# A change to a kernel

A Trainium2 kernel in raw Bass. Each change is traced through the code before it is run; then its result is given, and at the end why.

## The inputs

From the reference program:

~~~python
D_MODEL = 1024
BATCH = 1
SEQ = 512
DEPTH = 1
DEC_BATCH = 8
DEC_SEQ = 16
PAST_LEN = 512
CHUNK = 64
Q_BLOCK = 128
HEAD_DIM = 64
A_HEADS = 8
A_KV_HEADS = 2
A_REP = A_HEADS // A_KV_HEADS
IDX_HEADS = 4
IDX_DIM = 64
TOPK_MAX = 256
B_HEADS = 8
N_BRANCH = 2
ROPE_THETA = 10000.0
N_EXPERTS = 16
N_GROUPS = 4
EXP_PER_GROUP = N_EXPERTS // N_GROUPS
TOP_K = 2
D_EXPERT = 512
RMS_EPS = 1e-6
A_WIDTH = A_HEADS * HEAD_DIM
B_WIDTH = B_HEADS * HEAD_DIM
IN_SIZES = (A_WIDTH, A_KV_HEADS * HEAD_DIM, A_KV_HEADS * HEAD_DIM, IDX_HEADS * IDX_DIM, IDX_DIM,
            IDX_HEADS, B_WIDTH, B_WIDTH, B_WIDTH, N_BRANCH * D_MODEL)
N_IN = sum(IN_SIZES)
kernel_name = "hybrid_dsa_stickbreak_moe_stream_step"
_drawn_inputs = setup_inputs
def setup_inputs(seed: int = 0) -> dict:
    key = jax.random.key(seed)
    ks = jax.random.split(key, 24)
    def nrm(k, shape, scale):
        return jax.random.normal(k, shape, jnp.float32) * scale
    return {
        "x_prompt": nrm(ks[0], (BATCH, SEQ, D_MODEL), 1.0),
        "x_sample": nrm(ks[1], (DEC_BATCH, DEC_SEQ, D_MODEL), 1.0),
        "cache_a_k": nrm(ks[2], (DEPTH, DEC_BATCH, PAST_LEN, A_KV_HEADS, HEAD_DIM), 1.0),
        "cache_a_v": nrm(ks[3], (DEPTH, DEC_BATCH, PAST_LEN, A_KV_HEADS, HEAD_DIM), 1.0),
        "cache_idx_k": nrm(ks[4], (DEPTH, DEC_BATCH, PAST_LEN, IDX_DIM), 1.0),
        "cache_b_k": nrm(ks[5], (DEPTH, DEC_BATCH, PAST_LEN, B_HEADS, HEAD_DIM), 1.0),
        "cache_b_v": nrm(ks[6], (DEPTH, DEC_BATCH, PAST_LEN, B_HEADS, HEAD_DIM), 1.0),
        "c_prompt": nrm(ks[7], (BATCH, D_MODEL), 1.0),
        "c_sample": nrm(ks[8], (DEC_BATCH, D_MODEL), 1.0),
        "norm1_g": 1.0 + nrm(ks[9], (DEPTH, D_MODEL), 0.02),
        "norm2_g": 1.0 + nrm(ks[10], (DEPTH, D_MODEL), 0.02),
        "w_ada": nrm(ks[11], (DEPTH, D_MODEL, 6 * D_MODEL), 0.5 * D_MODEL ** -0.5),
        "b_ada": nrm(ks[12], (DEPTH, 6 * D_MODEL), 0.01),
        "w_in": nrm(ks[13], (DEPTH, D_MODEL, N_IN), D_MODEL ** -0.5),
        "qn_g": 1.0 + nrm(ks[14], (DEPTH, HEAD_DIM), 0.02),
        "kn_g": 1.0 + nrm(ks[15], (DEPTH, HEAD_DIM), 0.02),
        "w_branch_a": nrm(ks[16], (DEPTH, A_WIDTH, D_MODEL), A_WIDTH ** -0.5),
        "w_branch_b": nrm(ks[17], (DEPTH, B_WIDTH, D_MODEL), B_WIDTH ** -0.5),
        "w_out": nrm(ks[18], (DEPTH, D_MODEL, D_MODEL), D_MODEL ** -0.5),
        "w_router": nrm(ks[19], (D_MODEL, N_EXPERTS), D_MODEL ** -0.5),
        "b_router": nrm(ks[20], (N_EXPERTS,), 0.01),
        "w_exp_gate": nrm(ks[21], (DEPTH, N_EXPERTS, D_MODEL, D_EXPERT), D_MODEL ** -0.5),
        "w_exp_up": nrm(ks[22], (DEPTH, N_EXPERTS, D_MODEL, D_EXPERT), D_MODEL ** -0.5),
        "w_exp_down": nrm(ks[23], (DEPTH, N_EXPERTS, D_EXPERT, D_MODEL), D_EXPERT ** -0.5),
    }
def setup_inputs(seed=0):
    import zlib
    import numpy as np
    out = dict(_drawn_inputs(seed))
    spreads = {}
    factors = {'norm1_g': 2.948, 'qn_g': 8.0, 'kn_g': 3.014}
    for name, (base, spread) in spreads.items():
        noise = np.random.default_rng([zlib.crc32(name.encode()), seed]).standard_normal(out[name].shape)
        drawn = base * np.exp(spread * noise) if base else spread * noise
        out[name] = __import__('jax').numpy.asarray(drawn.astype(out[name].dtype))
    for name, factor in factors.items():
        out[name] = (out[name] * factor).astype(out[name].dtype)
    return out
~~~

## The kernel

This version passes the check below. Parts that the changes do not touch are left out, as marked.

~~~python
from contextlib import ExitStack
import numpy as np
import concourse.bass as bass
from concourse import mybir
F32 = mybir.dt.float32
BF16 = mybir.dt.bfloat16
I32 = mybir.dt.int32
U32 = mybir.dt.uint32
ALU = mybir.AluOpType
ACT = mybir.ActivationFunctionType
X = mybir.AxisListType.X
P = 128
D = 1024
KD = D // P
SEQ = 512
DEC_B, DEC_S, PAST = 8, 16, 512
NT = SEQ // P + DEC_B * DEC_S // P
TOK = NT * P
SMP = NT - 1
HD = 64
# ... lines 21 to 24 left out
NE, NG, EPG = 16, 4, 4
# ... lines 26 to 35 left out
OUT_OF_REACH = -3.0e38
# ... lines 37 to 44 stand in the diff
SLAB = 4096
# ... lines 46 to 51 left out
O_OA = O_VA + 640
# ... lines 53 to 59 stand in the diff
O_ST = O_MB + 960
O_TMP = O_ST + 180
N_TMP = 9830
MEM = O_TMP + N_TMP
def host_constants():
    i = np.arange(P)
    ident = np.eye(P, dtype=np.float32)
    neg_tri = -(i[:, None] >= i[None, :]).astype(np.float32)
    neg_ones = -np.ones((P, P), np.float32)
    own = (i[:, None] // DEC_S) == (i[None, :] // DEC_S)
    own_batch = np.where(own, 0.0, OUT_OF_REACH).astype(np.float32)
# ... lines 71 to 89 stand in the diff
    cb[:, 256:384] = np.where((i[None, :] // CHUNK) <= (i[:, None] // CHUNK), 0.0, -BIG)
# ... lines 91 to 107 left out
def build(nc, a, o, scratch):
    ctx = ExitStack()
    with ctx:
        def sem(name):
            return ctx.enter_context(nc.semaphore(name))
        mem = ctx.enter_context(nc.sbuf_tensor("mem", [P, MEM], F32))
        ps = ctx.enter_context(nc.psum_tensor("ps", [P, 8 * 512], F32))
        def view(at, n, pat=None, **dims):
            v = mem[:, at:at + n]
            return v if pat is None else v.rearrange(pat, **dims)
        def bview(at, n, pat=None, **dims):
# ... lines 119 to 144 left out
        ident = view(O_CF, 128)
# ... lines 146 to 151 left out
        eps = view(O_CF + 544 + UNITS, 1)
# ... lines 153 to 162 stand in the diff
        before_b = bview(O_CB + 192, 128)
        ones_b = bview(O_CB + 256, 128)
        pick_b = bview(O_CB + 320, 1024, "p (b n) -> p b n", b=DEC_B)
# ... lines 166 to 169 left out
        st = O_ST
# ... lines 171 to 234 left out
        rt = O_TMP + 4096
# ... lines 236 to 260 left out
        in_job_w = view(O_TMP + 7168 + 5 * P + 15 * UNITS, 10 * UNITS, "p (c j) -> p c j", j=UNITS)
# ... lines 262 to 294 stand in the diff
            return ps[:, 512 * i:512 * i + n]
        xp = a["x_prompt"].rearrange("b s d -> (b s) d")
# ... lines 297 to 304 stand in the diff
        def out_rows(name, t):
# ... lines 306 to 309 left out
        def slab_moves(s, n):
# ... lines 311 to 329 left out
            if s[0] in ("ak", "av"):
                v = f.rearrange("p (b c n) -> p b c n", b=DEC_B, c=4)
                src = a["cache_a_k" if s[0] == "ak" else "cache_a_v"][0].rearrange("b (c p) h d -> b p c (h d)", p=P)
# ... lines 333 to 459 left out
        def result(eng, key):
            eng.wait_ge(full[place[key][0]], nfull[key])
            return bank(place[key][0])
        def was_read(eng, key):
            eng.wait_ge(free[place[key][0]], place[key][1] + 1)
# ... lines 465 to 474 stand in the diff
        ro_st = (ro_st0, ro_st1)
        act_did, dve_did, pool_did = sem("act_did"), sem("dve_did"), sem("pool_did")
        (rows_zero, m9_first, modT_ready, hT_act, hT_dve) = (
            sem(n) for n in "rows_zero m9_first modT_ready hT_act hT_dve".split())
        (s9_ready, s9T_ready, m9_raw, m9_ready, h_sums, h_ready, sq_ready, ss10_ready,
         rms10_ready, ro_ready, qibd_ready, relu_used, kbt_ready, vb_ready, mask_ready) = (
            sem(n) for n in "s9_ready s9T_ready m9_raw m9_ready h_sums h_ready sq_ready ss10_ready "
                            "rms10_ready ro_ready qibd_ready relu_used "
                            " kbt_ready vb_ready mask_ready".split())
        (qabd_ready, nmax_ready, exp_ready, prob_ready, pT_act, pT_dve, av_done) = (
            sem(n) for n in " qabd_ready nmax_ready exp_ready prob_ready pT_act pT_dve av_done".split())
        (qbbd_ready, z_full, l_ready, sp_ready, cum_full, att_ready, kcT_act, kcT_dve, bv_done, ob_ready, ob_full,
         zq_full, zq_ready) = (
            sem(n) for n in "qbbd_ready z_full l_ready sp_ready cum_full att_ready kcT_act kcT_dve bv_done ob_ready "
                            "ob_full zq_full zq_ready".split())
        (sg_ready, gb_ready, merged, merge_read, x1_ready, sum2_ready, h2_ready, h2T_ready, e_in, e_out,
         sel_ready, jobs_ready, slots_ready, wo_done) = (
# ... lines 492 to 499 stand in the diff
        gx_ld = [sem(f"gate_half_loaded{g}") for g in range(2)]
# ... lines 501 to 513 stand in the diff
                self.eng, self.s, self.n = eng, s, 0
# ... lines 515 to 517 left out
            def settle(self):
                self.eng.wait_ge(self.s, self.n)
        def two_banks(sl):
            return ps[:, 512 * sl:512 * sl + 1024].rearrange("p (g n) -> p g n", g=2)
        def bcast(v, shape, axis):
            return v.unsqueeze(axis).broadcast_to(shape)
# ... lines 524 to 541 left out
        def _(sp):
# ... lines 543 to 545 left out
            for n, s in enumerate(slabs):
                if n >= NSLAB:
                    sp.wait_ge(slab_used, n - NSLAB + 1)
                for dst, src in slab_moves(s, n):
                    sp.dma_start(dst, src).then_inc(slab_ld[n % NSLAB], 16)
                if s == ("b", XB - 1):
                    sp.wait_ge(av_done, NA)
                    for w, n_ in enumerate(("cache_b_k", "cache_b_v")):
                        sp.dma_start(xb[w], a[n_][0, XB].rearrange("(c p) h d -> p c (h d)", p=P)).then_inc(xb_ld, 16)
                if n == NSLAB + 1:
                    sp.dma_start(view(O_CB, NCB // 2), a["const_b"]).then_inc(cb_ld, 16)
                if s == ("brb",):
                    sp.wait_ge(bv_done, NB)
                    sp.wait_ge(rows_st, 160)
                    for g in range(2):
# ... lines 561 to 567 stand in the diff
                expert_part(0, w)
            expert_part(1, 0)
            sp.wait_ge(wo_done, 1)
# ... lines 571 to 573 left out
            sp.wait_ge(e_in, 1)
            expert_part(2, 1)
# ... lines 576 to 589 stand in the diff
            g = nc.gpsimd
            for n_, at in (("b_ada", 0), ("norm1_g", 48), ("norm2_g", 56)):
                row = a[n_].rearrange("a (r n) -> (a r) n", n=P)
                pool.dma_start(rows_t[at:at + row.shape[0]], row).then_inc(rows_ld, 16)
            pool.wait_ge(rows_zero, 1)
            for i, n_ in enumerate(("qn_g", "kn_g")):
                pool.dma_start(rows_t[64 + i:65 + i, 0:HD], a[n_]).then_inc(rows_ld, 16)
            pool.wait_ge(slab_ld[1], 16)
            pool.dma_start(rot, a["rotary"]).then_inc(rot_ld, 16)
            def second_scale(i):
# ... lines 600 to 603 left out
                g.tensor_tensor(m, m, g9[:, i - 8, :], ALU.mult).then_inc(m9_ready, 1)
            g.memset(zeros, 0.0).then_inc(zeros_ready, 1)
            for t in range(NT):
# ... lines 607 to 613 stand in the diff
                pool.dma_start(out_rows("av", t), va[:, t, :]).then_inc(rows_st, 16)
# ... lines 615 to 619 left out
            for j in range(4):
                pool.dma_start(dst[j], m9[32 * j:32 * j + NCOND, 0:4, :]).then_inc(mod_st, 16)
# ... lines 622 to 636 left out
            for i in range(16):
# ... lines 638 to 642 left out
                g.tensor_tensor(mergedT[:, m, 320 * h:320 * h + 320], gb[i % 2][0], gb[i % 2][1],
                                ALU.add).then_inc(merged, 1)
# ... lines 645 to 651 stand in the diff
            for t in range(NT):
                pool.wait_ge(h2_ready, 2 * t + 2)
                pool.dma_start(h2d[P * t:P * t + P, :], h2[t % 2]).then_inc(h2_st[t % 2], 16)
            for t in range(NT):
                pool.dma_start(yd[P * t:P * t + P, :], x1[:, t, :]).then_inc(x1_st, 16)
            pool.wait_ge(slots_ready, 1)
            pool.wait_ge(h2_st[0], 48)
            pool.wait_ge(h2_st[1], 32)
# ... lines 660 to 707 stand in the diff
            pool.wait_ge(kb_st[0], 48)
            pool.wait_ge(kb_st[1], 32)
        @block.scalar
        def _(act):
# ... lines 712 to 779 left out
            for m in range(4):
                for h in range(2):
                    r = result(act, ("qb", m, h))
                    read(("qb", m, h), s.activation(qbT[:, m, 320 * h:320 * h + 320], r[:, 0:320], ACT.Copy,
                                                    scale=HD ** -0.5))
# ... lines 785 to 789 left out
            for j in range(4):
                r = result(act, ("idxT", j))
# ... lines 792 to 798 stand in the diff
# ... lines 799 to 926 left out
            for t in range(NT + 1):
# ... lines 928 to 944 left out
                if t < NT:
# ... lines 946 to 948 left out
                    s.activation(rstd2[:, t:t + 1], ssum2[:, t:t + 1], ACT.Sqrt, scale=1.0 / D, bias=eps).then_inc(sum2_ready, 1)
# ... lines 950 to 952 left out
            act.wait_ge(entries_ready, 1)
            s.activation(at_pos, at_pos_b, ACT.Copy).then_inc(at_pos_ready, 1)
            act.wait_ge(unit_w_ready, 1)
# ... lines 956 to 976 stand in the diff
            v = nc.vector
            def step(ins):
                own(ins)
                own.settle()
# ... lines 981 to 1005 left out
            for half in range(2):
# ... lines 1007 to 1020 left out
                wide = [P, 4, DEC_B, DEC_S]
# ... lines 1022 to 1029 left out
            for t in range(NT):
                x_ = tok[:, t, 0:960].rearrange("p (h d) -> p h d", d=HD)
# ... lines 1032 to 1053 left out
            for h in range(IH):
                for par in range(2):
                    src = featT[HD * (h % 2):HD * (h % 2) + HD, 5 + h // 2, SEQ:TOK].rearrange(
# ... lines 1057 to 1123 left out
            def sample_query(n):
# ... lines 1125 to 1128 left out
                if n < 8:
                    dst = qa_bd[hs, :, HD * h + DEC_S * k:HD * h + DEC_S * k + DEC_S]
                    src = featT[hs, k, SEQ:TOK]
                else:
                    dst, src = qb_bd[hs, :, k, DEC_S * h:DEC_S * h + DEC_S], qbT[hs, k, SEQ:TOK]
# ... lines 1134 to 1291 left out
            lg, aff, bi, ing, bm, oh1, oh2, pr, sb, t1, t2 = (R3[k] for k in "lg aff bi ing bm oh1 oh2 pr sb t1 t2".split())
# ... lines 1293 to 1297 left out
            dve.wait_ge(e_out, 100)
# ... lines 1299 to 1307 stand in the diff
            own(v.tensor_tensor(R4["s"], b4[:, :, :, 2], b4[:, :, :, 3], ALU.min))
# ... lines 1309 to 1337 left out
            dve.wait_ge(h2_st[0], 48)
# ... lines 1339 to 1356 stand in the diff
            for i, oh in enumerate((oh1, oh2)):
                step(v.tensor_tensor(t2, sb, oh, ALU.mult))
                step(v.tensor_reduce(slotf[:, :, i], t2, X, ALU.add))
            entries, wide = slotf.rearrange("p t i -> p (t i)"), [P, 2 * NT, UNITS]
# ... lines 1361 to 1364 left out
            for i in range(2):
                own(v.tensor_tensor(in_job[:, :, i, :], in_job[:, :, 2, :], bcast(entry_part[i], wide, 2), ALU.mult))
# ... lines 1367 to 1385 stand in the diff
                own(v.tensor_tensor(ew[:, :, i], aw[i], rden, ALU.mult))
            own.settle()
# ... lines 1388 to 1400 stand in the diff
            v.tensor_copy(unit_w[:, 0:UNITS], r[:, 0:UNITS]).then_inc(unit_w_ready, 1)
# ... lines 1402 to 1425 stand in the diff
            def slab_wait(s):
# ... lines 1427 to 1433 left out
            def turn4(dst, blocks):
                for k, b in enumerate(blocks):
                    last = tr(dst[:, P * k:P * k + P], b, ident)
                return last
# ... lines 1438 to 1444 left out
            def ada(i, used=1):
                n = slab_wait(("ada", i))
                b = may_fill(("ada", i))
                for k in range(KD + 1):
                    for j in range(4):
                        w, x_ = ((s9T[:, k, :], slab_k[n][:, k, P * j:P * j + P]) if k < KD else
# ... lines 1451 to 1885 left out
            pe.wait_ge(jobs_ready, 1)
            def hold(sm, val):
# ... lines 1888 to 1936 stand in the diff
def _out_shapes():
    p, s = (1, 1, SEQ), (1, DEC_B, DEC_S)
# ... lines 1939 to 1942 left out
def kernel(**inputs):
    import concourse.bacc as bacc
    from concourse.bass_utils import run_bass_kernel_spmd
# ... lines 1946 to 1951 stand in the diff
        a[name] = nc.dram_tensor(f"in_{name}", arr.shape, mybir.dt.from_np(arr.dtype), kind="ExternalInput").ap()
    shapes = _out_shapes()
# ... lines 1954 to 1960 stand in the diff
    return (y[0:SEQ].reshape(1, SEQ, D), y[SEQ:TOK].reshape(DEC_B, DEC_S, D)) + \
        tuple(r.results[0][f"out_{i}"] for i in range(2, len(shapes)))
~~~

## The check

Each version is built for the chip and then run in the instruction-level simulator with its race detector on. The run must end, and the outputs must be finite and agree with the reference within bounds. A version can fail by a data race, a semaphore race, a deadlock, NaN or inf, wrong values, a read of memory that it has not written, or a refusal by the build. The simulator fills memory that was never written with NaN and refuses most reads of bytes that still belong to an earlier tile.

## Change 1, to the kernel above

~~~diff
--- before.py
+++ after.py
@@ -37,8 +37,13 @@
 TAKEN = -3.39e38
 TAKEN_BELOW = -3.2e38
 COL = dict(qa=0, kvq=512, kiwi=1024, qb=1092, kb=1604, vb=2116, gl=2628)
-UNIT = 64
-UNITS = NE + 2 * TOK // UNIT
+UNIT = 32
+NQ = P // UNIT
+UNITS = 2 * NE + 36
+PAIRS = UNITS // 2
+MOST = TOK // UNIT
+QUART = D // NQ
+ORDER = [EPG * (e % NG) + e // NG for e in range(NE)]
 HALF = D // 2
 NCOND = 1 + DEC_B
 EXP_LN_SET = 6
@@ -53,7 +58,7 @@
 O_OB = O_OA + 2560
 O_H = O_OB + 2560
 O_CF = O_H + 5120
-NCF = 5 * 128 + 16 + 16 + 2 * UNITS + 4 * NT + 4 + 16
+NCF = 5 * 128 + 16 + 16 + UNITS + 4 * NT + MOST + 4 + 16
 O_CB = O_CF + NCF
 NCB = 5 * 128 + 2 * 8 * 128
 O_MB = O_CB + NCB // 2
@@ -71,19 +76,21 @@
     cf = np.zeros((P, NCF), np.float32)
     cf[:, 0:512] = np.concatenate([ident, neg_tri, neg_ones, own_batch], 1)
     cf[:, 512:528] = np.arange(16)
-    cf[:, 528:544] = np.arange(16) // EPG
+    cf[:, 528:544] = np.arange(16) % NG
     cf[:, 544:544 + UNITS] = np.arange(UNITS)
     cf[:, 544 + UNITS] = EPS
     c = 545 + UNITS
     token = np.repeat(np.arange(TOK).reshape(NT, P).T, 2, axis=1)
-    cf[:, c:c + 2 * NT] = 128 * (token // 64)
-    cf[:, c + 2 * NT:c + 4 * NT] = 2 * (token % 64)
+    cf[:, c:c + 2 * NT] = 64 * NQ * (token // 64)
+    cf[:, c + 2 * NT:c + 4 * NT] = NQ * (token % 64)
     c += 4 * NT
-    cf[:, c:c + UNITS] = UNIT * (1 + np.arange(UNITS))
-    cf[:, c + UNITS] = 2 * (TOK + i % UNIT)
-    cf[:, c + UNITS + 1:c + UNITS + 1 + P] = np.arange(P) % UNIT
-    cf[:, c + UNITS + 1 + P] = i // UNIT
-    cf[:, c + UNITS + 2 + P:c + UNITS + 18 + P] = (i[:, None] % 32) == np.arange(16)
+    cf[:, c:c + MOST] = UNIT * (1 + np.arange(MOST))
+    c += MOST
+    for j in range(2):
+        cf[:, c + j] = NQ * (TOK + UNIT * j + i % UNIT)
+    cf[:, c + 2:c + 2 + P] = np.arange(P) % UNIT
+    cf[:, c + 2 + P] = i // UNIT
+    cf[:, c + 3 + P:c + 19 + P] = (i[:, None] % 32) == np.arange(16)
     cb = np.zeros((P, NCB), np.float32)
     cb[:, 0:128] = ident
     cb[:, 128:256] = np.where(i[:, None] < i[None, :], 0.0, -BIG)
@@ -153,10 +160,13 @@
         at = O_CF + 545 + UNITS
         entry_part = [view(at + 2 * NT * i, 2 * NT) for i in range(2)]
         at += 4 * NT
-        job_end, spare_row = view(at, UNITS), view(at + UNITS, 1)
-        iota_p = view(at + UNITS + 1, P)
-        row_half = view(at + UNITS + 1 + P, 1)
-        sum_groups = view(at + UNITS + 2 + P, 16)
+        job_end = view(at, MOST)
+        at += MOST
+        spare_row = [view(at + j, 1) for j in range(2)]
+        iota_p = view(at + 2, P)
+        row_quart = view(at + 2 + P, 1)
+        sum_groups = view(at + 3 + P, 16)
+        assert at + 19 + P == O_CB
         ident_b = bview(O_CB, 128)
         later_b = bview(O_CB + 64, 128)
         chunk_b = bview(O_CB + 128, 128)
@@ -262,33 +272,35 @@
         assert 7168 + 5 * P + 25 * UNITS <= N_TMP
         dest, slot_token = view(O_TMP + 1280, UNITS), view(O_TMP + 1280 + UNITS, UNITS)
         cond_f, cond_i = view(O_TMP + 1280 + 2 * UNITS, UNITS), view(O_TMP + 1280 + 3 * UNITS, UNITS).bitcast(I32)
-        g2_rows = view(O_TMP + 2048, HALF)
-        yw = view(O_TMP + 2688, HALF)
-        cond_row = view(O_TMP + 2048 + HALF, UNITS + TOK // UNIT + 2).bitcast(U32)
-        idx_g2 = view(O_TMP + 2048 + HALF + UNITS + TOK // UNIT + 2, 1).bitcast(U32)
+        assert 4 * UNITS <= 320
+        g2_rows = [view(O_TMP + 2048 + QUART * j, QUART) for j in range(2)]
+        tb = O_TMP + 2560
+        ids = view(tb, 6 * (PAIRS + 3), "p (r k j) -> p r k j", k=3, j=2).bitcast(U32)
+        tb += 6 * (PAIRS + 3)
+        idx_out = [view(tb + 2 * j, 2).bitcast(U32) for j in range(2)]
+        idx_in = [view(tb + 4 + j, 1).bitcast(U32) for j in range(2)]
+        unit_n, unit_0, pairs = view(tb + 6, NE).bitcast(I32), view(tb + 22, NE).bitcast(I32), view(tb + 38, 1).bitcast(I32)
+        unit_w = view(tb + 39, UNITS + MOST)
+        odd_i, odd_f, pairs_f = view(tb + 39 + UNITS + MOST, 1).bitcast(I32), view(tb + 40 + UNITS + MOST, 1), view(tb + 41 + UNITS + MOST, 1)
+        assert tb + 42 + UNITS + MOST <= O_TMP + 4096
         cnt = view(rt + 80, 16); nt = view(rt + 96, 16)
         ends = [view(rt + 128 + 16 * i, 16) for i in range(2)]; base = view(rt + 160, 16)
         brb = view(st, 16)
         sel_b = bview(rt + 290, 80, "p (t e) -> p t e", t=NT)
-        found = view(rt + 330, 2 * NT * UNITS, "p (c j) -> p c j", j=UNITS)
-        over = view(rt + 330, NE * 9, "p (e k) -> p e k", k=9)
-        assert rt + 330 + 2 * NT * UNITS <= O_TMP + 7168
-        ids = view(st, 2 * (UNITS + TOK // UNIT + 2), "p (j a) -> p j a", a=2).bitcast(U32)
-        unit_n = view(st + 96, NE).bitcast(I32)
-        unit_0 = view(st + 112, NE).bitcast(I32)
-        idx_in, idx_out = (view(st + 128 + i, 1).bitcast(U32) for i in range(2))
-        unit_w = view(st + 130, UNITS + TOK // UNIT)
-        assert 130 + UNITS + TOK // UNIT <= 180
+        over = view(rt + 330, NE * (MOST - 2), "p (e k) -> p e k", k=MOST - 2)
+        assert rt + 330 + NE * (MOST - 2) <= O_TMP + 7168
         mw_at = [SLAB * (slab_no[("bra",)] % NSLAB), SLAB * (slab_no[("brb",)] % NSLAB), O_QB, O_QB + SLAB,
                  SLAB * (slab_no[("wo", 0)] % NSLAB), SLAB * (slab_no[("wo", 1)] % NSLAB), O_F, O_QB + 2 * SLAB, O_TMP + N_TMP - SLAB]
         assert O_QB + 3 * SLAB <= 33792 and rt + 330 <= O_TMP + N_TMP - SLAB
         mw = [view(i, SLAB) for i in mw_at]
-        hx = view(O_TMP, HALF)
-        hxT = view(O_TMP + 512, HALF, "p (c r) -> p c r", r=P)
-        sil = [view(O_TMP + 1024 + 128 * i, 128) for i in range(2)]
-        hid = [view(O_TMP + 1280 + 128 * i, 128) for i in range(2)]
-        hidT = [view(O_TMP + 1536 + 128 * i, 128) for i in range(2)]
-        yj = view(33792, HALF)
+        hx = [view(O_TMP + QUART * j, QUART) for j in range(2)]
+        hx_any = view(O_TMP, 2 * QUART)
+        hx_turn = view(O_TMP + 512, QUART)
+        hxT = view(O_TMP + 768, QUART, "p (c r) -> p c r", r=P)
+        sil, hid = view(O_TMP + 1024, P), view(O_TMP + 1152, P)
+        hidT = view(O_TMP + 1600, P)
+        yj = [view(33792 + QUART * j, QUART) for j in range(2)]
+        yj_any, g2_any = view(33792, 2 * QUART), view(O_TMP + 2048, 2 * QUART)
         ysum = [view(1024 * t, 1024) for t in range(NT)]
         zeros = view(O_TMP + 8470, 1024)
         def bank(i, n=512):
@@ -297,8 +309,8 @@
         xs = a["x_sample"].rearrange("b s d -> (b s) d")
         w_in, w_ada = a["w_in"][0], a["w_ada"][0]
         modd, h2d, yd = scratch
-        h2_halves, y_halves = (r.rearrange("r (h n) -> (r h) n", h=2) for r in (h2d, yd))
-        mod_halves = modd.rearrange("c (h n) -> (c h) n", n=HALF)
+        h2_quarts, y_quarts = (r.rearrange("r (h n) -> (r h) n", h=NQ) for r in (h2d, yd))
+        mod_quarts = modd.rearrange("c (h n) -> (c h) n", n=QUART)
         rows2 = {n: (o[i].rearrange("l b s h d -> (l b s) (h d)"), o[j].rearrange("l b s h d -> (l b s) (h d)"))
                  for n, i, j in (("ak", 2, 7), ("av", 3, 8), ("bk", 5, 10), ("bv", 6, 11))}
         rows2["ix"] = (o[4].rearrange("l b s d -> (l b s) d"), o[9].rearrange("l b s d -> (l b s) d"))
@@ -465,10 +477,10 @@
         def read(key, ins):
             ins.then_inc(free[place[key][0]], 1)
         (c_ld, cb_ld, c9_ld, rows_ld, m9_st0, m9_st1, rot_ld, rows_st, kb_st0, kb_st1, bc2_ld,
-         x1_ld,  h2_st0, h2_st1, g2_ld, entries_ready,
+         x1_ld,  h2_st0, h2_st1, entries_ready,
          ro_st0, ro_st1) = (
             sem(n) for n in "c_ld cb_ld c9_ld rows_ld m9_st0 m9_st1 rot_ld rows_st kb_st0 kb_st1 bc2_ld "
-                            "x1_ld h2_st0 h2_st1 g2_ld entries_ready "
+                            "x1_ld h2_st0 h2_st1 entries_ready "
                             "ro_st0 ro_st1".split())
         m9_st, kb_st, h2_st = ((m9_st0, m9_st1), (kb_st0, kb_st1),
                                       (h2_st0, h2_st1))
@@ -492,8 +504,7 @@
             sem(n) for n in "sg_ready gb_ready merged merge_read x1_ready sum2_ready h2_ready h2T_ready e_in "
                             "e_out sel_ready jobs_ready slots_ready wo_done".split())
         later_ready = sem("later_ready")
-        yw_ready, yw_free = sem("yw_ready"), sem("yw_free")
-        mod_st, x1_st, idx_g2_ready, cond_ready = sem("mod_st"), sem("x1_st"), sem("idx_g2_ready"), sem("cond_ready")
+        mod_st, x1_st, idx_ready, cond_ready = sem("mod_st"), sem("x1_st"), sem("idx_ready"), sem("cond_ready")
         lgs_ready = sem("lgs_ready")
         weights_ready, at_pos_ready, unit_w_ready = (sem(n) for n in "weights_ready at_pos_ready unit_w_ready".split())
         xb_ld = sem("xb_ld")
@@ -501,13 +512,13 @@
         w_ld = [sem(f"expert_part_loaded{i}") for i in range(9)]
         gate_used, up_used, down_used = sem("gate_used"), sem("up_used"), sem("down_used")
         wr_ld, tables_zero = sem("wr_ld"), sem("tables_zero")
-        idx_in_ready, idx_out_ready, hx_ld, x_full, hxT_ready = (
-            sem(n) for n in "idx_in_ready idx_out_ready hx_ld x_full hxT_ready".split())
+        hx_ld, g2_ld, y_st = ([sem(f"{n}{j}") for j in range(2)] for n in ("rows_loaded", "scale_loaded", "rows_added"))
+        x_in, hx_ready, x_full, hxT_ready = (sem(n) for n in "x_in hx_ready x_full hxT_ready".split())
         gate_full, up_full, sil_done, hid_done, hT_full, hidT_done = (
-            [sem(f"{n}{i}") for i in range(2)] for n in "gate_full up_full sil_done hid_done hT_full hidT_done".split())
-        down_full, yj_ready, y_st = (sem(n) for n in "down_full yj_ready y_st".split())
-        held = {e: sem(f"held_{e}") for e in ("act", "dve", "pe", "pool")}
-        zeros_ready, zeros_st, y_all = sem("zeros_ready"), sem("zeros_st"), sem("y_all")
+            sem(n) for n in "gate_full up_full sil_done hid_done hT_full hidT_done".split())
+        down_full, y_go, yj_ready = (sem(n) for n in "down_full y_go yj_ready".split())
+        held = {e: sem(f"held_{e}") for e in ("act", "dve", "pe", "pool", "sp")}
+        zeros_ready = sem("zeros_ready")
         tile_ld = [sem(f"tile_loaded{t}") for t in range(NT)]
         class Own:
             def __init__(self, eng, s):
@@ -561,7 +572,7 @@
                         sp.dma_start(gx[g], by_k(w_in, COL["gl"] + D * g + 512, 512)).then_inc(gx_ld[g], 16)
             def expert_part(e, w):
                 k = 3 * (e % 3) + w
-                src = a[("w_exp_gate", "w_exp_up", "w_exp_down")[w]][0, e].rearrange("(k p) n -> p k n", p=P)
+                src = a[("w_exp_gate", "w_exp_up", "w_exp_down")[w]][0, ORDER[e]].rearrange("(k p) n -> p k n", p=P)
                 sp.dma_start(mw[k].rearrange("p (k n) -> p k n", k=4 if w == 2 else KD), src).then_inc(w_ld[k], 16)
             sp.wait_ge(merge_read, 1)
             for w in range(3):
@@ -576,14 +587,21 @@
             sp.wait_ge(slots_ready, 1)
             sp.wait_ge(h2_st[0], 48)
             sp.wait_ge(h2_st[1], 32)
-            sp.wait_ge(hx_ld, 16)
+            sp.wait_ge(hx_ld[0], 16)
             sp.wait_ge(unit_w_ready, 1)
             expert_part(2, 2)
             for e in range(3, NE):
                 for w, part_used in enumerate((gate_used, up_used, down_used)):
                     sp.wait_ge(part_used, e - 2)
                     expert_part(e, w)
-            sp.wait_ge(y_all, 1)
+            def hold(sm, val):
+                sp.wait_ge(sm, val)
+                sp.sem_inc(held["sp"], 1)
+            n = nc.sync.value_load(pairs[0:1, 0:1], min_val=1, max_val=PAIRS)
+            for j in range(2):
+                hold(y_st[j], n * 16 + 16)
+                hold(hx_ld[j], n * 16 + 48 - 16 * j)
+                hold(g2_ld[j], n * 16 + 16)
         @block.gpsimd
         def _(pool):
             own = Own(pool, pool_did)
@@ -607,7 +625,7 @@
                 pool.wait_ge(ro_ready, t + 1)
                 if t == 0:
                     pool.wait_ge(zeros_ready, 1)
-                    pool.dma_start(yd[TOK:TOK + UNIT, :], zeros[0:UNIT]).then_inc(zeros_st, 16)
+                    pool.dma_start(yd[TOK:TOK + 2 * UNIT, :], zeros[0:2 * UNIT]).then_inc(y_st[1], 16)
                 rs_ = ro[t % 2]
                 pool.dma_start(out_rows("ak", t), rs_[:, 512:640]).then_inc(ro_st[t % 2], 16)
                 pool.dma_start(out_rows("ix", t), rs_[:, 896:960]).then_inc(ro_st[t % 2], 16)
@@ -645,7 +663,7 @@
             pool.wait_ge(merge_read, 1)
             pool.dma_start(x1[:, 0:SMP, :], xp.rearrange("(t p) n -> p t n", p=P)).then_inc(x1_ld, 16)
             pool.dma_start(x1[:, SMP, :], xs).then_inc(x1_ld, 16)
-            pool.dma_start(brb, a["b_router"].unsqueeze(0).broadcast_to([P, NE])).then_inc(y_st, 16)
+            pool.dma_start(brb, a["b_router"].unsqueeze(0).broadcast_to([P, NE])).then_inc(y_st[0], 16)
             own(g.memset(wr, 0.0))
             own.settle()
             pool.dma_start(wr[:, :, 0:NE], a["w_router"].rearrange("(k p) n -> p k n", k=KD)).then_inc(wr_ld, 16)
@@ -660,48 +678,50 @@
             def hold(sm, v):
                 pool.wait_ge(sm, v)
                 pool.sem_inc(held["pool"], 1)
-            def gather(u, n):
-                g.tensor_copy(idx_in, ids[:, u, 0:1].rearrange("p j a -> p (j a)")).then_inc(idx_in_ready, 1)
-                hold(idx_in_ready, n)
-                pool.indirect_dma_start(hx, None, h2_halves,
-                                        bass.IndirectOffsetOnAxis(ap=idx_in, axis=0)).then_inc(hx_ld, 16)
-            def gather_scale(u, n):
-                g.tensor_copy(idx_g2, cond_row[:, u]).then_inc(idx_g2_ready, 1)
-                hold(idx_g2_ready, n)
-                pool.indirect_dma_start(g2_rows, None, mod_halves,
-                                        bass.IndirectOffsetOnAxis(ap=idx_g2, axis=0)).then_inc(g2_ld, 16)
-            gather(slice(0, 1), 1)
-            pool.wait_ge(x_full, 1)
-            gather(slice(1, 2), 2)
-            pool.sem_inc(yw_free, 1)
+            def gather(j, at):
+                pool.indirect_dma_start(hx[j], None, h2_quarts, bass.IndirectOffsetOnAxis(ap=at, axis=0)).then_inc(hx_ld[j], 16)
+            def gather_scale(j, at):
+                pool.indirect_dma_start(g2_rows[j], None, mod_quarts,
+                                        bass.IndirectOffsetOnAxis(ap=at, axis=0)).then_inc(g2_ld[j], 16)
+            gather(0, ids[:, 0, 0, 0:1])
+            gather(1, ids[:, 0, 0, 1:2])
+            for j in range(2):
+                pool.wait_ge(hx_ld[j], 16)
+                pool.sem_inc(x_in, 1)
+                pool.wait_ge(hx_ready, j + 1)
+                gather(j, ids[:, 1, 0, j:j + 1])
             pool.wait_ge(cond_ready, 1)
             pool.wait_ge(mod_st, 64)
             pool.wait_ge(m9_st[0], 64)
-            gather_scale(slice(0, 1), 1)
+            for j in range(2):
+                gather_scale(j, ids[:, 1, 1, j:j + 1])
+            pool.wait_ge(hx_ld[0], 32)
+            pool.sem_inc(x_in, 1)
+            pool.wait_ge(hx_ready, 3)
+            gather(0, ids[:, 2, 0, 0:1])
+            pool.wait_ge(hx_ld[1], 32)
+            pool.sem_inc(x_in, 1)
             pool.wait_ge(x1_st, 16 * NT)
-            pool.wait_ge(zeros_st, 16)
-            for e in range(NE):
-                n = g.value_load(unit_n[0:1, e:e + 1], min_val=1, max_val=TOK // UNIT)
-                at = g.value_load(unit_0[0:1, e:e + 1], min_val=0, max_val=UNITS - 1)
-                with pool.Fori(0, n) as i:
-                    u = at + i
-                    hold(x_full, u + 2)
-                    gather(bass.ds(u + 2, 1), u + 3)
-                    hold(y_st, u * 16 + 16)
-                    g.tensor_copy(idx_out, ids[:, bass.ds(u, 1), 1:2].rearrange("p j a -> p (j a)")).then_inc(idx_out_ready, 1)
-                    hold(yw_ready, u + 1)
-                    hold(g2_ld, u * 16 + 16)
-                    g.tensor_tensor(yj, yw, g2_rows, ALU.mult).then_inc(yj_ready, 1)
-                    hold(idx_out_ready, u + 1)
-                    hold(yj_ready, u + 1)
-                    pool.sem_inc(yw_free, 1)
-                    pool.indirect_dma_start(y_halves, bass.IndirectOffsetOnAxis(ap=idx_out, axis=0), yj, None,
-                                            compute_op=ALU.add).then_inc(y_st, 16)
-                    gather_scale(bass.ds(u + 1, 1), u + 2)
-            hold(y_st, (at + n) * 16 + 16)
-            hold(hx_ld, (at + n) * 16 + 32)
-            hold(g2_ld, (at + n) * 16 + 16)
-            pool.sem_inc(y_all, 1)
+            pool.wait_ge(y_st[0], 16)
+            pool.wait_ge(y_st[1], 16)
+            pool.wait_ge(jobs_ready, 1)
+            n = g.value_load(pairs[0:1, 0:1], min_val=1, max_val=PAIRS)
+            with pool.Fori(0, n) as i:
+                for j in range(2):
+                    hold(g2_ld[j], i * 16 + 16)
+                    hold(y_st[j], i * 16 + 16)
+                    pool.sem_inc(y_go, 1)
+                    g.tensor_copy(idx_out[j], ids[:, bass.ds(i + 2, 1), 1:3, j].rearrange("p r k -> p (r k)")).then_inc(idx_ready, 1)
+                    hold(hx_ready, i * 2 + j + 4)
+                    g.tensor_copy(idx_in[1 - j], ids[:, bass.ds(i + 2 + j, 1), 0, 1 - j]).then_inc(idx_ready, 1)
+                    hold(idx_ready, i * 4 + 2 * j + 2)
+                    gather(1 - j, idx_in[1 - j])
+                    hold(hx_ld[j], i * 16 + 48)
+                    pool.sem_inc(x_in, 1)
+                    hold(yj_ready, i * 2 + j + 3)
+                    pool.indirect_dma_start(y_quarts, bass.IndirectOffsetOnAxis(ap=idx_out[j][:, 1:2], axis=0), yj[j], None,
+                                            compute_op=ALU.add).then_inc(y_st[j], 16)
+                    gather_scale(j, idx_out[j][:, 0:1])
             pool.wait_ge(rows_st, 160)
             pool.wait_ge(ro_st[0], 96)
             pool.wait_ge(ro_st[1], 64)
@@ -792,7 +812,7 @@
                 read(("idxT", j), s.activation(idxT[:, j, :], r, ACT.Copy))
             act.wait_ge(ro_st[0], 96)
             act.wait_ge(ro_st[1], 64)
-            act.wait_ge(zeros_st, 16)
+            act.wait_ge(y_st[1], 16)
             for h in range(IH):
                 r = result(act, ("sdot", h))
                 read(("sdot", h), s.activation(relu[0][:, h, 0:PAST], r, ACT.Relu))
@@ -956,21 +976,26 @@
             def hold(sm, val):
                 act.wait_ge(sm, val)
                 act.sem_inc(held["act"], 1)
+            def copy_rows(at):
+                s.activation(hx_turn, hx_any[:, at], ACT.Copy).then_inc(hx_ready, 1)
+            act.wait_ge(x_in, 1)
+            copy_rows(slice(0, QUART))
+            act.wait_ge(x_in, 2)
+            act.wait_ge(x_full, 1)
+            copy_rows(slice(QUART, 2 * QUART))
+            act.wait_ge(jobs_ready, 1)
             for e in range(NE):
-                if e == 0:
-                    act.wait_ge(jobs_ready, 1)
-                n = s.value_load(unit_n[0:1, e:e + 1], min_val=1, max_val=TOK // UNIT)
+                n = s.value_load(unit_n[0:1, e:e + 1], min_val=2, max_val=MOST + 1)
                 at = s.value_load(unit_0[0:1, e:e + 1], min_val=0, max_val=UNITS - 1)
                 with act.Fori(0, n) as i:
                     u = at + i
-                    for c in range(2):
-                        hold(gate_full[c], u + 1)
-                        s.activation(sil[c], bank(1 + 2 * c, 128), ACT.Silu).then_inc(sil_done[c], 1)
-                    hold(down_full, u + 1)
-                    hold(yw_free, u + 1)
-                    s.activation(yw, bank(7), ACT.Copy, scale=unit_w[:, bass.ds(u, 1)]).then_inc(yw_ready, 1)
+                    hold(gate_full, u + 1)
+                    s.activation(sil, bank(1, P), ACT.Silu).then_inc(sil_done, 1)
+                    hold(x_in, u + 3)
+                    hold(x_full, u + 2)
+                    copy_rows(bass.ds((u & 1) * QUART, QUART))
                 act.sem_inc(gate_used, 1)
-                act.sem_inc(down_used, 1)
+            act.sem_inc(hx_ready, 1)
         @block.vector
         def _(dve):
             own = Own(dve, dve_did)
@@ -1299,9 +1324,9 @@
             step(v.tensor_reduce(rsm, aff, X, ALU.add))
             step(v.reciprocal(rrc, rsm))
             step(v.tensor_tensor(aff, aff, bcast(rrc, full3, 2), ALU.mult))
-            dve.wait_ge(y_st, 16)
+            dve.wait_ge(y_st[0], 16)
             step(v.tensor_tensor(bi, aff, bcast(brb, full3, 1), ALU.add))
-            b4 = bi.rearrange("p t (g e) -> p t g e", e=EPG)
+            b4 = bi.rearrange("p t (e g) -> p t g e", g=NG)
             own(v.tensor_tensor(R4["p"], b4[:, :, :, 0], b4[:, :, :, 1], ALU.max))
             own(v.tensor_tensor(R4["q"], b4[:, :, :, 0], b4[:, :, :, 1], ALU.min))
             own(v.tensor_tensor(R4["r"], b4[:, :, :, 2], b4[:, :, :, 3], ALU.max))
@@ -1339,18 +1364,15 @@
             dve.wait_ge(h2_st[1], 32)
             r = result(dve, "cnt")
             step(v.tensor_copy(cnt, r[:, 0:NE]))
-            wide = [P, NE, 9]
-            step(v.tensor_tensor(over, bcast(job_end[:, 0:9], wide, 1), bcast(cnt, wide, 2), ALU.is_lt))
+            wide = [P, NE, MOST - 2]
+            step(v.tensor_tensor(over, bcast(job_end[:, 1:MOST - 1], wide, 1), bcast(cnt, wide, 2), ALU.is_lt))
             step(v.tensor_reduce(nt, over, X, ALU.add))
-            step(v.tensor_scalar(nt, nt, 1.0, None, ALU.add))
+            step(v.tensor_scalar(nt, nt, 2.0, None, ALU.add))
             njobs = nt
             step(v.tensor_tensor_scan(ends[0], njobs, njobs, 0.0, ALU.add, ALU.max))
             end = ends[0]
             step(v.tensor_tensor(base, end, njobs, ALU.subtract))
-            own(v.tensor_copy(unit_n, njobs))
             own(v.tensor_copy(unit_0, base))
-            own.settle()
-            dve.sem_inc(jobs_ready, 1)
             step(v.tensor_scalar(base, base, float(UNIT), None, ALU.mult))
             r = result(dve, "pre")
             step(v.tensor_tensor(sb, r[:, 0:NT * NE].rearrange("p (t e) -> p t e", t=NT), bcast(base, full3, 1), ALU.add))
@@ -1367,19 +1389,32 @@
             own(v.tensor_tensor(at_pos_b, bcast(iota_p, [P, 2 * NT, P], 1), bcast(entry_pos, [P, 2 * NT, P], 2), ALU.is_equal))
             own.settle()
             dve.sem_inc(entries_ready, 1)
+            own(v.memset(ids, 0))
+            step(v.tensor_copy(odd_i, end[:, NE - 1:NE]))
+            step(v.tensor_scalar(odd_i, odd_i, 1, None, ALU.bitwise_and))
+            step(v.tensor_copy(odd_f, odd_i))
+            own(v.tensor_tensor(pairs_f, end[:, NE - 1:NE], odd_f, ALU.add))
+            step(v.tensor_tensor(nt[:, NE - 1:NE], nt[:, NE - 1:NE], odd_f, ALU.add))
+            own(v.tensor_scalar(pairs, pairs_f, 0.5, None, ALU.mult))
+            own(v.tensor_copy(unit_n, nt))
+            own.settle()
+            dve.sem_inc(jobs_ready, 1)
             for i, oh in enumerate((oh1, oh2)):
                 step(v.tensor_tensor(t2, aff, oh, ALU.mult))
                 step(v.tensor_reduce(aw[i], t2, X, ALU.add))
             step(v.tensor_tensor(den, aw[0], aw[1], ALU.add))
             r = result(dve, "slots")[:, 0:3 * UNITS].rearrange("p (a j) -> p a j", a=3)
-            own(v.memset(ids[:, UNITS:UNITS + 2, :], 0))
+            by_pair = [t_.rearrange("p (r j) -> p r j", j=2) for t_ in (slot_token, dest, cond_f)]
             step(v.tensor_copy(slot_token, r[:, 0, :]))
             step(v.tensor_tensor(slot_token, slot_token, r[:, 1, :], ALU.add))
-            own(v.tensor_scalar(ids[:, 0:UNITS, 0], slot_token, row_half, None, ALU.add))
+            own(v.tensor_scalar(ids[:, 0:PAIRS, 0, :], by_pair[0], row_quart, None, ALU.add))
             own(v.tensor_scalar(dest, r[:, 2, :], -1.0, None, ALU.add))
             own.settle()
-            step(v.scalar_tensor_tensor(dest, dest, spare_row, slot_token, ALU.mult, ALU.subtract))
-            step(v.tensor_scalar(ids[:, 0:UNITS, 1], dest, -1.0, row_half, ALU.mult, ALU.add))
+            for j in range(2):
+                own(v.scalar_tensor_tensor(by_pair[1][:, :, j], by_pair[1][:, :, j], spare_row[j], by_pair[0][:, :, j], ALU.mult,
+                                           ALU.subtract))
+            own.settle()
+            step(v.tensor_scalar(ids[:, 2:PAIRS + 2, 2, :], by_pair[1], -1.0, row_quart, ALU.mult, ALU.add))
             dve.sem_inc(slots_ready, 1)
             step(v.reciprocal(rden, den))
             for i in range(2):
@@ -1388,13 +1423,12 @@
             own(v.tensor_tensor(in_job_w, in_job[:, :, 2, :], bcast(ew.rearrange("p t i -> p (t i)"), wide, 2), ALU.mult))
             own.settle()
             dve.sem_inc(weights_ready, 1)
-            step(v.tensor_scalar(cond_f, slot_token, 2.0 * (SEQ - DEC_S), 0.0, ALU.subtract, ALU.max))
+            step(v.tensor_scalar(cond_f, slot_token, float(NQ * (SEQ - DEC_S)), 0.0, ALU.subtract, ALU.max))
             step(v.tensor_copy(cond_i, cond_f))
-            step(v.tensor_scalar(cond_i, cond_i, (2 * DEC_S).bit_length() - 1, None, ALU.logical_shift_right))
+            step(v.tensor_scalar(cond_i, cond_i, (NQ * DEC_S).bit_length() - 1, None, ALU.logical_shift_right))
             step(v.tensor_copy(cond_f, cond_i))
-            step(v.tensor_scalar(cond_f, cond_f, 12.0, 10.0, ALU.mult, ALU.add))
-            own(v.memset(cond_row[:, UNITS:UNITS + 2], 0))
-            own(v.tensor_scalar(cond_row[:, 0:UNITS], cond_f, row_half, None, ALU.add))
+            step(v.tensor_scalar(cond_f, cond_f, 6.0 * NQ, 5.0 * NQ, ALU.mult, ALU.add))
+            own(v.tensor_scalar(ids[:, 1:PAIRS + 1, 1, :], by_pair[2], row_quart, None, ALU.add))
             own.settle()
             dve.sem_inc(cond_ready, 1)
             r = result(dve, "slot_w")
@@ -1402,24 +1436,41 @@
             def hold(sm, val):
                 dve.wait_ge(sm, val)
                 dve.sem_inc(held["dve"], 1)
-            def turn_x():
-                v.tensor_copy(hxT, bank(0).rearrange("p (c r) -> p c r", c=4)).then_inc(hxT_ready, 1)
+            def rows_turned():
+                v.tensor_copy(hxT, bank(0, QUART).rearrange("p (c r) -> p c r", c=2)).then_inc(hxT_ready, 1)
+            def hidden_turned(u):
+                hold(hT_full, u)
+                v.tensor_copy(hidT, bank(5, P)).then_inc(hidT_done, 1)
+            def scaled_rows(u):
+                hold(down_full, u)
+                hold(y_go, u)
+                at = bass.ds(((u + 1) & 1) * QUART, QUART)
+                v.scalar_tensor_tensor(yj_any[:, at], bank(7, QUART), unit_w[:, bass.ds(u - 1, 1)], g2_any[:, at], ALU.mult,
+                                       ALU.mult).then_inc(yj_ready, 1)
+            def unit(u, before=True):
+                if before:
+                    hidden_turned(u)
+                hold(sil_done, u + 1)
+                hold(up_full, u + 1)
+                v.tensor_tensor(hid, sil, bank(2, P), ALU.mult).then_inc(hid_done, 1)
+                hold(x_full, u + 2)
+                rows_turned()
+                if before:
+                    scaled_rows(u)
+            dve.sem_inc(yj_ready, 2)
             dve.wait_ge(x_full, 1)
-            turn_x()
+            rows_turned()
             for e in range(NE):
-                n = v.value_load(unit_n[0:1, e:e + 1], min_val=1, max_val=TOK // UNIT)
-                at = v.value_load(unit_0[0:1, e:e + 1], min_val=0, max_val=UNITS - 1)
-                with dve.Fori(0, n) as i:
-                    u = at + i
-                    for c in range(2):
-                        hold(sil_done[c], u + 1)
-                        hold(up_full[c], u + 1)
-                        v.tensor_tensor(hid[c], sil[c], bank(2 + 2 * c, 128), ALU.mult).then_inc(hid_done[c], 1)
-                        hold(hT_full[c], u + 1)
-                        v.tensor_copy(hidT[c], bank(5)[:, P * c:P * c + P]).then_inc(hidT_done[c], 1)
-                    hold(x_full, u + 2)
-                    turn_x()
+                n = v.value_load(unit_n[0:1, e:e + 1], min_val=2, max_val=MOST + 1)
+                at = v.value_load(unit_0[0:1, e:e + 1], min_val=2 if e else 0, max_val=UNITS - 1)
+                unit(at, before=e > 0)
+                if e:
+                    dve.sem_inc(down_used, 1)
+                with dve.Fori(1, n) as i:
+                    unit(at + i)
                 dve.sem_inc(up_used, 1)
+            hidden_turned(at + n)
+            scaled_rows(at + n)
         @block.tensor
         def _(pe):
             mm, tr = nc.tensor.matmul, nc.tensor.transpose
@@ -1888,49 +1939,57 @@
                 pe.wait_ge(sm, val)
                 pe.sem_inc(held["pe"], 1)
             def turn_x():
-                turn4(bank(0), [hx[:, P * c:P * c + P] for c in range(4)]).then_inc(x_full, 1)
-            def project(w, b, c, done):
+                for c in range(2):
+                    last = tr(bank(0)[:, P * c:P * c + P], hx_turn[:, P * c:P * c + P], ident)
+                last.then_inc(x_full, 1)
+            def project(w, b, done):
                 for k in range(KD):
-                    x_ = hxT[:, k % 4, UNIT * (k // 4):UNIT * (k // 4) + UNIT]
-                    for h in range(2):
-                        last = mm(b[UNIT * h:UNIT * h + UNIT, 0:P], x_, w[:, k, 256 * h + P * c:256 * h + P * c + P],
+                    x_ = hxT[:, k % 2, UNIT * (k // 2):UNIT * (k // 2) + UNIT]
+                    for h in range(NQ):
+                        last = mm(b[UNIT * h:UNIT * h + UNIT, 0:P], x_, w[:, k, P * h:P * h + P],
                                   start=(k == 0), stop=(k == KD - 1), skip_group_check=True)
                 last.then_inc(done, 1)
-            def turn_h(c):
-                tr(bank(5)[:, P * c:P * c + P], hid[c], ident).then_inc(hT_full[c], 1)
-            def down(w, c):
-                for h in range(2):
-                    for n in range(2):
-                        last = mm(bank(7)[UNIT * n:UNIT * n + UNIT, :], hidT[c][:, UNIT * h:UNIT * h + UNIT],
-                                  w[:, 2 * h + c, 512 * n:512 * n + 512], start=(c == 0 and h == 0), stop=(c == 1 and h == 1),
+            def turn_h():
+                tr(bank(5, P), hid, ident).then_inc(hT_full, 1)
+            def down(w):
+                for h in range(NQ):
+                    for n_ in range(NQ):
+                        last = mm(bank(7)[UNIT * n_:UNIT * n_ + UNIT, 0:QUART], hidT[:, UNIT * h:UNIT * h + UNIT],
+                                  w[:, h, QUART * n_:QUART * n_ + QUART], start=(h == 0), stop=(h == NQ - 1),
                                   skip_group_check=True)
-                return last
-            pe.wait_ge(hx_ld, 16)
+                last.then_inc(down_full, 1)
+            def parts(e):
+                return [mw[3 * (e % 3) + w].rearrange("p (k n) -> p k n", k=4 if w == 2 else KD) for w in range(3)]
+            def last_down(u, e):
+                pe.wait_ge(w_ld[3 * (e % 3) + 2], 16 * (e // 3 + 1))
+                hold(hidT_done, u)
+                hold(yj_ready, u + 1)
+                down(parts(e)[2])
+            def unit(u, e, e_before):
+                hold(hxT_ready, u + 1)
+                if e_before is not None:
+                    hold(hid_done, u)
+                project(parts(e)[0], bank(1), gate_full)
+                if e_before is not None:
+                    turn_h()
+                project(parts(e)[1], bank(2), up_full)
+                hold(hx_ready, u + 2)
+                turn_x()
+                if e_before is not None:
+                    last_down(u, e_before)
+            pe.wait_ge(hx_ready, 1)
             turn_x()
             for e in range(NE):
-                n = nc.tensor.value_load(unit_n[0:1, e:e + 1], min_val=1, max_val=TOK // UNIT)
-                at = nc.tensor.value_load(unit_0[0:1, e:e + 1], min_val=0, max_val=UNITS - 1)
-                part = [mw[3 * (e % 3) + w].rearrange("p (k n) -> p k n", k=4 if w == 2 else KD) for w in range(3)]
+                n = nc.tensor.value_load(unit_n[0:1, e:e + 1], min_val=2, max_val=MOST + 1)
+                at = nc.tensor.value_load(unit_0[0:1, e:e + 1], min_val=2 if e else 0, max_val=UNITS - 1)
                 for w in range(2):
                     pe.wait_ge(w_ld[3 * (e % 3) + w], 16 * (e // 3 + 1))
-                with pe.Fori(0, n) as i:
-                    u = at + i
-                    hold(hxT_ready, u + 1)
-                    project(part[0], bank(1), 0, gate_full[0])
-                    project(part[1], bank(2), 0, up_full[0])
-                    project(part[0], bank(3), 1, gate_full[1])
-                    hold(hid_done[0], u + 1)
-                    turn_h(0)
-                    project(part[1], bank(4), 1, up_full[1])
-                    hold(hidT_done[0], u + 1)
-                    pe.wait_ge(w_ld[3 * (e % 3) + 2], 16 * (e // 3 + 1))
-                    down(part[2], 0)
-                    hold(hid_done[1], u + 1)
-                    turn_h(1)
-                    hold(hx_ld, u * 16 + 32)
-                    turn_x()
-                    hold(hidT_done[1], u + 1)
-                    down(part[2], 1).then_inc(down_full, 1)
+                unit(at, e, e - 1 if e else None)
+                with pe.Fori(1, n) as i:
+                    unit(at + i, e, e)
+            hold(hid_done, at + n)
+            turn_h()
+            last_down(at + n, NE - 1)
 _INS = ["x_prompt", "x_sample", "cache_a_k", "cache_a_v", "cache_idx_k", "cache_b_k", "cache_b_v", "c_prompt", "c_sample",
         "norm1_g", "norm2_g", "w_ada", "b_ada", "w_in", "qn_g", "kn_g", "w_branch_a", "w_branch_b", "w_out", "w_router",
         "b_router", "w_exp_gate", "w_exp_up", "w_exp_down"]
@@ -1946,6 +2005,8 @@
     nc = bacc.Bacc("TRN2", target_bir_lowering=False, num_devices=1)
     arrays, a = {}, {}
     given = {n: np.ascontiguousarray(inputs[n]) for n in _INS}
+    given["w_router"] = np.ascontiguousarray(inputs["w_router"][:, ORDER])
+    given["b_router"] = np.ascontiguousarray(inputs["b_router"][ORDER])
     given.update(host_constants())
     for name, arr in given.items():
         arrays[f"in_{name}"] = arr
@@ -1954,7 +2015,7 @@
     outs = [None, None] + [nc.dram_tensor(f"out_{i}", s, F32, kind="ExternalOutput").ap()
                            for i, s in enumerate(shapes) if i >= 2]
     scratch = (nc.dram_tensor("mod_rows", (NCOND, 6 * D), F32).ap(), nc.dram_tensor("h2_rows", (TOK, D), F32).ap(),
-               nc.dram_tensor("out_y", (TOK + UNIT, D), F32, kind="ExternalOutput").ap())
+               nc.dram_tensor("out_y", (TOK + 2 * UNIT, D), F32, kind="ExternalOutput").ap())
     build(nc, a, outs, scratch)
     r = run_bass_kernel_spmd(nc, [arrays], core_ids=[0])
     y = r.results[0]["out_y"]
~~~

### Trace

1. The diff in order.
- Constants: UNIT 32, NQ 4, UNITS 68, PAIRS 34, MOST 20, QUART 256, and the expert permutation ORDER.
- NCF, `host_constants` and views: group of position e becomes `e % NG`; two spare rows; `row_quart`.
- Scratch views: `ids`, `idx_*`, `unit_*`, `pairs` at O_TMP+2560; hx, g2, yj in two halves; `hx_turn` added.
- DRAM views in quarters of a row.
- Semaphores: hx_ld, g2_ld, y_st per half; x_in, hx_ready, y_go, idx_ready new; zeros_st, yw_*, y_all gone.
- SP: weights by ORDER and final drains. Pool: paired loop. ACT: row copies. DVE: tables and units. PE: units with delayed down.
- Host: router columns permuted, out_y 704 rows.

2. Constants. NCF = 640+32+68+20+20+4+16 = 800. The views run 545+68 = 613, +20 = 633, +20 = 653, +147 = 800, so `assert at + 19 + P == O_CB` holds. Growth is 16 words. 7168+640+25*68 = 9508 <= 9830 holds.

3. Scratch. hx 0..512, hx_turn ..768, hxT ..1024, sil ..1152, hid ..1280; dest and cond tables 1280..1552; hidT 1600..1728; g2 2048..2560; ids 222 words to 2782; the rest ends at 2912, below 4096. `over` is 288 words, and mw[8] starts at O_TMP+5734. New names are disjoint among themselves. Views left out cannot be placed.

4. Can the unit count exceed 68? `nt` is 2 plus the count of ends 64..608 below cnt; 640 gives 20. An expert with e extra units needs at least 32(e+1)+1 entries and e <= 18, so 1280 entries give at most 36 extras: 32+36 = 68. An odd total T adds one empty unit to the last expert, at most 21 = MOST+1. Bounds agree with every `max_val`.

5. Table values. Token parts 256*(token//64) and 4*(token%64) stay exact in bf16 (2304, 252). Empty slots give 4*(640+32j+i%32)+q, inside 704 rows. Condition index: subtract 1984, shift 6, times 24 plus 20: token 512 gives 44, quarter 20 of row 1. `ids` keeps input at row r, scale at r+1, destination at r+2; the loop reads rows up to 36 of 37, and `v.memset(ids, 0)` fills the tails. unit_w index reaches at most 87 of 88. A tail read closes here.

6. Matmul shapes. Partition 32q+row of hx holds features 256q..; turned, chunk k is `hxT[:, k % 2, 32*(k//2):...]`, which matches. Outputs start at partitions 0, 32, 64, 96, legal tiles. Does `start` in one quadrant wipe another's sum? The Trainium skill's PSUM page clears a bank per written quadrant, and each block owns one. Down sums h = 0..3 per quadrant likewise.

7. PE, ACT and DVE, u = 0: PE turns hx_turn (x_full 1), DVE makes hxT_ready 1, PE projects (gate_full 1, up_full 1), waits hx_ready 2, x_full 2. ACT: silu, x_in 3, x_full 2, copies unit 2 (hx_ready 3). u = 1: PE waits hxT_ready 2 and hid_done 1, which also frees banks 1 and 2; hT_full 1; x_full 3; hidT_done 1, yj_ready 2 (from `dve.sem_inc(yj_ready, 2)`); down_full 1. DVE scales unit 0 after y_go 1, yj_ready 3, and u = 2 asks exactly 3. Bank 5 and hidT are freed by hidT_done and down_full. No cycle appears.

8. Pool. Before the loop hx_ld is 48 and 32, g2_ld 16 each, x_in 4. i = 0, j = 0: y_go 1, hx_ready 4, idx_ready 2, gather(1) of unit 5, hx_ld[0] 48, x_in 5, yj_ready 3, scatter. j = 1: hx_ready 5, idx_ready 4, gather(0) of unit 6, hx_ld[1] 48, x_in 6, yj_ready 4. idx_in[0] is rewritten only after hx_ld[0] reaches 64 in the next trip. idx_out[j] waits g2_ld[j] and y_st[j]. SP's drains are 48+16n and 32+16n for hx_ld, 16+16n for the others; all agree.

9. Two scatter-adds can be in flight, units u and u+1, since y_st is per half. The Trainium skill's DMA page says overlapping accumulates lose writes. Can they share a row? Within one expert a token occurs once. Across a boundary, adjacent positions belong to groups e%4 and (e+1)%4, and each expert has at least two units, so units u and u+1 span at most adjacent experts. The names `ing` and `bm` indicate both picks inside one group; those lines are left out. Spare rows differ by half. u+2 waits for u. This closes on the printed grouping.

10. Weight slots. `down_used` rises after the next expert's first `scaled_rows`, hence after the last down of the previous one; `expert_part(3, 2)` wants 1, reached at position 1. gate_used and up_used follow the held gate_full and up_full. No deadlock: positions 1 and 2 use weights already requested.

11. End of ACT. The last copy raises hx_ready to T+2; then `act.sem_inc(hx_ready, 1)` gives T+3, which Pool's last trip needs. Can T+2 be met early? The copy has no wait between it and the increment, and the PSUM page says a sequencer increment may fire before an engine instruction completes. Pool's wait for T+2 guards gather(1) into hx[1], which that copy reads. If `sem_inc` runs on the sequencer, two increments can meet that wait; if it goes through ACT's FIFO, they are ordered. The printed lines do not say which form it takes. The suspicion stays open, confined to one wait at the end; PE needs at most T+1, which it already holds.

12. Remaining reads. DVE's unit_w read is ordered through unit_w_ready, ACT's copy and x_full. SP, Pool, PE and ACT all load counts after jobs_ready or slots_ready, following `own.settle()`. ORDER permutes router columns, bias and expert weights alike, and `b4` uses "(e g)".

13. Weighing. Values, capacities and loop counts agree. The riskiest new access is the overlapped scatter-add, closed by ORDER and the two-unit minimum. The remaining risk is step 11, a possible semaphore race rather than a certain one. The forecast is a pass, with a semaphore race as the leading alternative.

Verdict before the run: it passes the check (chance of passing: 62 in 100).

### Result

The version failed with a semaphore race.

~~~text
SemaphoreRace: Pool (I-520) waits for semaphore $228 hx_ready >= 50, which can be met by Activation (I-2587) (incremented it to 50) and also by Activation (I-2591) (incremented it to 51): on hardware the wait may pass after either.
~~~

## Trying a fix

Step 11 found this. T is 48: the last copy raises `hx_ready` to 50 (I-2587), the bare `act.sem_inc(hx_ready, 1)` to 51 (I-2591), and Pool's I-520 waits for 50. The extra increment must be ordered after the copy's completion, so ACT itself should wait first.

~~~diff
--- before.py
+++ after.py
@@ -996,4 +996,5 @@
                     copy_rows(bass.ds((u & 1) * QUART, QUART))
                 act.sem_inc(gate_used, 1)
+            hold(hx_ready, at + n + 2)
             act.sem_inc(hx_ready, 1)
         @block.vector
~~~

The new wait asks for `at + n + 2`, which is T+2 and is raised by ACT's own last copy, so it needs nothing from another engine and cannot deadlock. The extra increment then follows every increment that Pool's wait counts, and Pool still gets T+3. The risk left is a second fault behind this one, perhaps in the overlapped scatter-adds or a final drain; the other printed counts agree. Chance of passing: 85 in 100.

The patched version passed the check.

The pass confirms the diagnosis and the loop's counts; the patched version was not run on a chip. The patch cures the fault: the increment to T+3 now follows the completion of the last `copy_rows`, so it can no longer stand in for T+2. ACT only waits for its own copy after its last unit, so no overlap between units and no part of the change is given up.

## Why change 1 failed

The rule is in the Trainium skill's PSUM page: a semaphore operation is a sequencer instruction, which waits only for earlier engine instructions to be dispatched, not completed. Before the change Pool guarded `hx` with `hold(x_full, u + 2)`, and only PE's transposes raised `x_full`, each on completion.

On a chip the early wait would let `gather(1 - j, ...)` overwrite hx[1] under the last copy. That copy moves unit 49, while PE's last `turn_x` uses unit 48, so no output depends on those bytes. The order is broken on hardware too, but the printed code shows no wrong output; a chip was not run.

The trace in hindsight. Step 11 found the pair, the T+2 wait and the copy of hx[1], then said "The printed lines do not say which form it takes" and left the suspicion open. The PSUM page it cites lists semaphore operations among the instructions run on the sequencer, so the `sem_inc` is not ordered behind ACT's FIFO. `hold(x_full, u + 2)` already guarantees 49 before the last copy is issued, so an early increment yields exactly the awaited value.

Step 13 then called this "a possible semaphore race rather than a certain one". Two increments that could each meet one wait stood unordered in the printed lines, so a semaphore race was the forecast to make. Step 11 also did not ask whether the copied bytes are used; unit 49 is never turned. The patched version passed with only that order added, so the check found no second fault behind it.

To carry over. When a `sem_inc` follows engine instructions that raise the same semaphore, with no wait for their completion and no drain between, treat it as unordered with them, and check whether any wait asks for a value that the `sem_inc` or one of them could supply. The extra increment is safe where it is ordered after that wait, or after the increments that the wait counts.
